# A change to a kernel

A Trainium2 kernel in raw Bass. Each change is traced through the code before it is run; then its result is given, and at the end why.

## The inputs

From the reference program:

~~~python
D_MODEL = 1024
BATCH = 1
SEQ = 256
DEPTH = 1
CHUNK = 64
PLE_DIM = 256
BRANCH_WIDTH = D_MODEL // 2
N_BRANCH = 4
SG_BLOCK = 128
SG_GROUPS = 4
SG_WIDTH = BRANCH_WIDTH
GLA_HEADS = 4
GLA_DK = 64
GLA_DV = BRANCH_WIDTH // GLA_HEADS
GLA_RANK = 16
GLA_TAU = 16.0
ATT_HEADS = 8
ATT_HD = BRANCH_WIDTH // ATT_HEADS
ATT_BAND = 9
MAX_REL = 256
REL_TABLE = CHUNK + MAX_REL
CONV_WIDTH = BRANCH_WIDTH
CONV_K = 31
D_FF = 4 * D_MODEL
EPS = 1e-6
NEG_INF = -1e30
IN_SPLITS = (SG_WIDTH, SG_WIDTH,
             GLA_HEADS * GLA_DK, GLA_HEADS * GLA_DK, GLA_HEADS * GLA_DV, GLA_HEADS * GLA_DV, GLA_RANK,
             ATT_HEADS * ATT_HD, ATT_HEADS * ATT_HD, ATT_HEADS * ATT_HD,
             CONV_WIDTH, CONV_WIDTH)
IN_COLS = 2 * SG_WIDTH + 2 * GLA_HEADS * GLA_DK + 2 * GLA_HEADS * GLA_DV + GLA_RANK + 3 * ATT_HEADS * ATT_HD + 2 * CONV_WIDTH
M_HEADS = 4
M_HEAD_DIM = 128
M_WIDTH = M_HEADS * M_HEAD_DIM
M_CONV = 4
M_CHUNK = 64
A_HEADS = 8
A_HEAD_DIM = 64
N_MOD = 6
def setup_inputs(seed=0):
    out = dict(first_inputs(seed))
    for name, value in second_inputs(seed + 1).items():
        if name != "x":
            out[name + "_2"] = value
    return out
def setup_inputs(seed=0):
    import zlib
    import numpy as np
    out = dict(_drawn_inputs(seed))
    spreads = {}
    factors = {'sg_ln_g': 4.262,
     'sg_ln_b': 8.0,
     'gla_b_a': 4.42,
     'gla_norm_g': 3.788,
     'conv_dw_b': 4.11,
     'conv_ln_g': 3.356,
     'conv_ln_b': 8.0,
     'b_gate': 8.0,
     'norm3_g': 8.0,
     'b_ple_gate': 8.0,
     'ada_b_2': 2.75,
     'norm1_g_2': 8.0,
     'norm2_g_2': 8.0,
     'normf_g_2': 26.611,
     'conv_b_2': 175.21,
     'm_norm_g_2': 31.552}
    for name, (base, spread) in spreads.items():
        noise = np.random.default_rng([zlib.crc32(name.encode()), seed]).standard_normal(out[name].shape)
        drawn = base * np.exp(spread * noise) if base else spread * noise
        out[name] = jnp.asarray(drawn.astype(out[name].dtype))
    for name, factor in factors.items():
        out[name] = (out[name] * factor).astype(out[name].dtype)
    return out
~~~

## The kernel

This version passes the check below. Parts that the changes do not touch are left out, as marked.

~~~python
from contextlib import ExitStack
import numpy as np
import concourse.bass as bass
from concourse import mybir
F32 = mybir.dt.float32
F32R = mybir.dt.float32r
I32 = mybir.dt.int32
ALU = mybir.AluOpType
ACT = mybir.ActivationFunctionType
AXX = mybir.AxisListType.X
D = 1024
T = 256
KD = 8
# ... lines 14 to 16 left out
EPS = 1e-6
# ... lines 18 to 88 left out
    off, at = {}, 0
# ... lines 90 to 119 left out
def slab_ends():
    out, u = {}, 0
    for name, (kind, w, lead, c0, m, K) in zip(NAMES, plan()):
# ... lines 123 to 127 left out
        else:
            u += m // 128 * K
# ... lines 130 to 135 stand in the diff
    "sg": ([14, 14], [8, 11, 12, 15, 16, 22, 24, 25, 26], [9, 23, 24]),
    "gla": ([19, 25, 28, 30, 32, 32, 34, 39], [20, 22, 24, 27, 29, 31, 36, 38, 41, 43],
            [20, 21, 22, 25, 33, 34, 37, 39, 42]),
    "att": ([n for h in range(4) for n in (44 + 6 * h, 48 + 6 * h, 50 + 6 * h)],
            [n for h in range(4) for n in (45 + 6 * h, 47 + 6 * h, 51 + 6 * h)],
# ... lines 141 to 151 stand in the diff
    "rope": [186, 188, 190, 192],
    "att2": [n for h in range(4) for n in (196 + 5 * h, 197 + 5 * h, 199 + 5 * h)] + [215],
# ... lines 154 to 159 left out
    def up(self, *name, by=1):
        self.n += by
        for each in (name if isinstance(name[0], tuple) else (name,)):
            self.value[each] = self.n
        return self.h, by
    def at(self, *name):
        return self.h, self.value[name] if self.fixed else 0
# ... lines 167 to 171 left out
    def wait_ge(self, h, value):
        if self.seen.get(h.name, 0) < value:
            self.seen[h.name] = value
            self.engine.wait_ge(h, value)
# ... lines 176 to 180 left out
def build(nc, A, out):
    ctx = ExitStack()
    COFF, NCOL = columns()
    PLAN = dict(zip(NAMES, plan()))
# ... lines 185 to 187 left out
    for name, after in STEPS.items():
        for of, each in zip(steps, after if isinstance(after, tuple) else (after,) * 3):
# ... lines 190 to 195 stand in the diff
        every = []
        def signals(names):
            of = [Signal(ctx.enter_context(nc.semaphore(name))) for name in names.split()]
            every.extend(of)
            return of
# ... lines 201 to 203 left out
        cols = sb("cols", [128, NCOL])
        mats = sb("mats", [128, NMAT])
        ones = sb("ones", [128, 128])
        cosT = sb("cosT", [128, T])
        sinT = sb("sinT", [128, T])
        H = sb("H", [128, KD, T])
        Ahi = sb("Ahi", [128, KD, T], F32R)
        Alo = sb("Alo", [128, KD, T], F32R)
        mod = sb("mod", [128, 48])
        modg = sb("modg", [128, 24])
        shb = sb("shb", [128, 8])
        t512 = [sb(f"t512_{i}", [128, 512]) for i in range(2)]
        nrm = sb("nrm", [128, 5 * T])
        acc, aw, std = nrm[:, 0:T], nrm[:, T:2 * T], nrm[:, 2 * T:3 * T]
        rbc, rbc2 = nrm[:, 3 * T:4 * T], nrm[:, 4 * T:5 * T]
        hv = [t512[i][:, j * T:(j + 1) * T] for i in range(2) for j in range(2)]
        banks = [ctx.enter_context(nc.psum_tensor(f"bank{i}", [128, 512], F32)) for i in range(8)]
        p1 = ExitStack()
        s1 = lambda name, shape, dt=F32: sb(name, shape, dt, p1)
        TB = s1("TB", [128, 8, 384])
        bc1 = s1("bc1", [128, 1792])
        sgw = s1("sgw", [128, 4, 128])
        wa2 = s1("wa2", [16, 256])
        gates = s1("gates", [128, 8, T])
        merged = s1("merged", [128, 8, T])
        u_t = merged[:, 0:4, :]
# ... lines 230 to 235 stand in the diff
        gq = s1("gq", [128, 2, T])
        gr = s1("gr", [128, 4, T])
        aT = nrm[:, 0:T]
        la = s1("la", [128, 2, 256])
        lb = s1("lb", [128, 2, 256])
        aq = s1("aq", [128, 4, T])
        ak = s1("ak", [128, 4, T])
        av = s1("av", [128, 2, 512])
# ... lines 244 to 250 stand in the diff
        P1 = s1("P1", [128, 2, 384])
        stat2 = s1("stat2", [128, 16])
        p1.close()
        p2 = ExitStack()
# ... lines 255 to 271 stand in the diff
        s3 = lambda name, shape, dt=F32: sb(name, shape, dt, p3)
# ... lines 273 to 279 left out
        ifg = s3("ifg", [128, T])
# ... lines 281 to 311 left out
        ident = mat("I")
        pairv = lambda b: b[:, :].rearrange("p (j t) -> p j t", j=2)
        flat = lambda t, p: t[:, 2 * p:2 * p + 2, :].rearrange("p a t -> p (a t)")
        half = lambda j: slice(j * T, (j + 1) * T)
# ... lines 316 to 320 left out
        x_in = signals("x0 x1 x2 x3")
        ar_in = signals("ar0 ar1 ar2")
        g1_in, cols_in, mats_in, bc1_in, sgw_in, wa2_in, tb_in, pos_in, pT_in, bc2_in, stored = signals(
            "g1 cols_l mats_l bc1_l sgw_l wa2_l tb_l pos_l pT_l bc2_l stored")
        hi, lo_v, mm, drained_s, drained_v = signals("hi lo_v mm drained_s drained_v")
        sq, added, summed, root, rstd = signals("sq added summed root rstd")
        ones_v, pad_g, sgm_g, tbm_g, mpad_g = signals("ones_v pad_g sgm_g tbm_g mpad_g")
        xh_s, xh_v = signals("xh_s xh_v")
        xa_m, xa_s, xa_v = signals("xa_m xa_s xa_v")
        xb_m, xb_s, xb_v = signals("xb_m xb_s xb_v")
# ... lines 331 to 334 left out
        emb_s, emb_v, emb_m = signals("emb_s emb_v emb_m")
        conv_v, conv_s, conv_pe = signals("conv_v conv_s conv_pe")
        sg_v, sg_s, sg_pe = signals("sg_v sg_s sg_pe")
        gla_v, gla_s, gla_pe = signals("gla_v gla_s gla_pe")
        att_v, att_s, att_pe = signals("att_v att_s att_pe")
# ... lines 340 to 346 stand in the diff
        ml_v, ml_s, ml_pe, rope_v, rope_pe = signals("ml_v ml_s ml_pe rope_v rope_pe")
        mo_s, gab_s, merge2_v, merge2_s = signals("mo_s gab_s merge2_v merge2_s")
        zg_v, zg_s, fg_s, out_v = signals("zg_v zg_s fg_s out_v")
# ... lines 350 to 356 left out
        def sync_program(sp):
            w = Waiting(sp)
            def load_slab(s):
                if s >= NRAW:
                    w.wait_ge(*hi.at(s - NRAW))
                    w.wait_ge(*low(s - NRAW))
                sp.dma_start(raw[:, s % NRAW, :], A["stream"][s]).then_inc(*raw_in[s % NRAW].up(s, by=16))
            def fetch(n):
# ... lines 365 to 371 stand in the diff
                fetch(1)
                for n in range(48):
                    fetch(n + 2)
                    yield
            tasks = {"ada": ada()}
            def load_x(p):
                sp.dma_start(H[:, 2 * p:2 * p + 2, :], A["xT"][:, 2 * p:2 * p + 2, :]).then_inc(*x_in[p].up("in", by=16))
            load_x(0)
# ... lines 380 to 385 stand in the diff
            load_slab(2)
            sp.dma_start(cols[:, 8:NCOL], A["cols"][:, 8:NCOL]).then_inc(*cols_in.up("in", by=16))
            load_slab(3)
            load_slab(4)
            sp.dma_start(mats[:, :], A["mats"]).then_inc(*mats_in.up("in", by=16))
            for s in range(5, 7):
                load_slab(s)
            for name in NAMES:
                if name == "gq":
                    sp.dma_start(TB[:, :, :], A["TB"]).then_inc(*tb_in.up("in", by=16))
                if name == "ff1":
                    w.wait_ge(*mm.at("wo", 3))
                    sp.dma_start(posi, A["pos"]).then_inc(*pos_in.up("in", by=16))
# ... lines 399 to 405 stand in the diff
                        continue
# ... lines 407 to 413 stand in the diff
                        sp.dma_start(bc1[:, :], A["bc1"]).then_inc(*bc1_in.up("in", by=16))
                        sp.dma_start(sgw[:, :, :], A["sgw"]).then_inc(*sgw_in.up("in", by=16))
                        sp.dma_start(wa2[:, :], A["wa2"]).then_inc(*wa2_in.up("in", by=16))
            for p in range(4):
                w.wait_ge(*out_v.at(p))
                sp.dma_start(out[:, 2 * p:2 * p + 2, :], H[:, 2 * p:2 * p + 2, :]).then_inc(*stored.up(p, by=16))
            w.wait_ge(*stored.at(3))
        def tensor_program(pe):
            w = Waiting(pe)
            def total(tag, b):
                w.wait_ge(*ones_v.at("set"))
                w.wait_ge(*added.at(tag, 3))
                pe.matmul(banks[b][:, 0:T], ones[:, :], acc, start=True, stop=True).then_inc(*summed.up(tag))
            def r1():
                w.wait_ge(*ones_v.at("set"))
                w.wait_ge(*added.at("r1", 3))
                for tt in range(2):
                    for j in range(2):
                        i = pe.matmul(banks[5][:, tt:tt + 1], t512[0][:, j * T + tt * 128:j * T + tt * 128 + 128],
                                      ones[:, 0:1], start=j == 0, stop=j == 1)
                i.then_inc(*summed.up("r1c"))
                for j in range(2):
                    i = pe.matmul(banks[3][:, 0:T], ones[:, :], t512[0][:, half(j)], start=j == 0, stop=j == 1)
                i.then_inc(*summed.up("r1"))
                yield
            def conv():
                w.wait_ge(*att_v.at("lo", 3))
                for ct in range(4):
                    w.wait_ge(*conv_v.at("tap", 30, ct))
                    i = pe.matmul(banks[3][:, 0:T], ones[:, :], cv[:, ct, :], start=ct == 0, stop=ct == 3)
                i.then_inc(*conv_pe.up("mean"))
                yield
                w.wait_ge(*conv_s.at("sq"))
                for ct in range(4):
                    i = pe.matmul(banks[3][:, 0:T], ones[:, :], ypad[:, ct, 0:T], start=ct == 0, stop=ct == 3)
                i.then_inc(*conv_pe.up("var"))
# ... lines 450 to 515 left out
            def att():
                for hp in range(4):
# ... lines 518 to 531 left out
                    for hf in range(2):
                        b, sp = banks[6 + hf], pbuf[hf][0]
# ... lines 534 to 541 left out
                    if hp:
                        w.wait_ge(*att_v.at("lo", hp - 1))
                    for hf in range(2):
                        h, pt = 2 * hp + hf, pbuf[hf][1]
                        o = banks[3][64 * hf:64 * hf + 64, 0:T]
                        w.wait_ge(*att_s.at("p", hp, hf))
                        pe.matmul(o, av[:, 0, h * 64:(h + 1) * 64], pt[:, 0:256], start=True, stop=False,
                                  skip_group_check=True)
                        pe.matmul(o[:, 128:256], av[:, 1, h * 64:(h + 1) * 64], pt[:, 256:384], start=False,
# ... lines 551 to 571 stand in the diff
                for tt in range(2):
                    i = pe.transpose(banks[3][:, tt * 128:tt * 128 + 128], ifg[:, tt * 128:(tt + 1) * 128], ident)
                i.then_inc(*ifg_pe.up("t"))
                for _ in range(4):
# ... lines 576 to 581 left out
            def mlstm():
# ... lines 583 to 626 left out
            def rope():
                for p in range(4):
                    b = banks[5 + p % 2]
                    w.wait_ge(*drained("aqk", p))
                    if p >= 2:
                        w.wait_ge(*rope_v.at("m", p - 2))
                    for j in range(2):
                        i = pe.matmul(b[:, j * T:(j + 1) * T], mat("RT"), a8[:, 2 * p + j, :], start=True, stop=True)
                    i.then_inc(*rope_pe.up(p))
                    yield
            def att2():
                for hp in range(4):
# ... lines 639 to 652 left out
                    for hf in range(2):
                        b, sp = banks[5 + hf], pbuf2[hf][0]
# ... lines 655 to 662 left out
                    else:
                        w.wait_ge(*root.at("A"))
                    for hf in range(2):
# ... lines 666 to 668 left out
                        pe.matmul(o, av2[:, 0, h * 64:(h + 1) * 64], pt[:, 0:256], start=True, stop=False,
                                  skip_group_check=True)
# ... lines 671 to 677 stand in the diff
                    w.wait_ge(*xh_v.at(k))
                    return Yhi[1 + k // 4][:, k % 4, :], Ylo[1 + k // 4][:, k % 4, :]
                if name == "br0":
                    w.wait_ge(*sg_s.at("hi", k // 2))
                    w.wait_ge(*sg_v.at("lo", k // 2))
                    return Yhi[0][:, k, :], Ylo[0][:, k, :]
                if name == "br1":
                    w.wait_ge(*gla_s.at("hi", k))
# ... lines 686 to 798 left out
            for name in NAMES[1:]:
                kind, _, _, _, m, K = PLAN[name]
                if kind == "T":
                    bs = [bank(name, tt) for tt in range(2)]
                    for k in range(K):
                        xh, xl = ready(name, k)
                        wh, wl = weights(m // 128)
                        for tt in range(2):
# ... lines 807 to 811 left out
                            if of:
                                i.then_inc(*mm.up(*of))
# ... lines 814 to 817 left out
                for p in range(-(-m // 2)):
                    nt = min(2, m - 2 * p)
                    b = bank(name, p)
# ... lines 821 to 827 stand in the diff
                        os = [b[:, half(j)] for j in range(2)]
                    for k in range(K):
                        xh, xl = ready(name, k)
                        for j in range(nt):
# ... lines 832 to 839 left out
                            if of:
                                i.then_inc(*mm.up(*of))
                            if u % SLAB == 0 and not last:
# ... lines 843 to 850 stand in the diff
                if name == "ple":
                    total("r3", 3)
                if name == "dn":
                    total("r5", 3)
        def vector_program(v):
# ... lines 856 to 866 left out
            def add_squares(tag, p, t):
                w.wait_ge(*sq.at(tag, p))
                if p:
                    w.wait_ge(*added.at(tag, p - 1))
                    v.tensor_tensor(acc, acc, t[:, 0:T], ALU.add).then_inc(*added.up(tag, p, 0))
                    w.wait_ge(*added.at(tag, p, 0))
                    v.tensor_tensor(acc, acc, t[:, T:2 * T], ALU.add).then_inc(*added.up((tag, p)))
                else:
                    v.tensor_tensor(acc, t[:, 0:T], t[:, T:2 * T], ALU.add).then_inc(*added.up((tag, p)))
            def reciprocal(tag, dst):
                w.wait_ge(*root.at(tag))
                v.reciprocal(dst, std).then_inc(*rstd.up(tag))
# ... lines 879 to 907 left out
            def r1():
                w.wait_ge(*root.at("r1c"))
                v.reciprocal(stat[:, 10:12], stat[:, 8:10]).then_inc(*rstd.up("r1c"))
                reciprocal("r1", rbc)
                yield
            def xa():
                w.wait_ge(*rstd.at("r1"))
                yield from split_x(lambda k: col("n1g", k), rbc, xa_m, xa_s, xa_v,
                                   lambda k: Ahi[:, k, :], lambda k: Alo[:, k, :])
# ... lines 917 to 925 left out
                            v.tensor_scalar(o, y, c, col("cb", ct), ALU.mult, ALU.add).then_inc(*conv_v.up("tap", j, ct))
# ... lines 927 to 973 left out
                        v.tensor_tensor(ov, bv, bias, ALU.add).then_inc(*sg_v.up("add", gp, n))
# ... lines 975 to 1069 left out
            def att():
                w.wait_ge(*tbm_g.at("set"))
                for hp in range(4):
                    scores(hp, 4, pbuf, stat2, lambda h: TB[:, h, :], att_v, att_s, att_pe)
                    yield
                    weigh(hp, pbuf, stat2, att_v, att_s)
                    yield
                    w.wait_ge(*att_s.at("hi", hp))
                    v.tensor_tensor(Ylo[1][:, hp, :], banks[3][:, 0:T], Yhi[1][:, hp, :].bitcast(F32), ALU.subtract
                                    ).then_inc(*att_v.up("lo", hp))
                    yield
            def att2():
                for hp in range(4):
                    scores(hp, 5, pbuf2, stat3, lambda h: mat("CM", 384), att2_v, att2_s, att2_pe)
                    yield
                    weigh(hp, pbuf2, stat3, att2_v, att2_s)
                    yield
                    yield
                    w.wait_ge(*att2_s.at("hi", hp))
                    v.tensor_tensor(Yalo[:, hp, :], t512[1 - hp % 2][:, 0:T], Yahi[:, hp, :].bitcast(F32),
                                    ALU.subtract).then_inc(*att2_v.up("lo", hp))
            def trig():
# ... lines 1092 to 1099 left out
                for dst, shift in ((sinT, 0.0), (cosT, hp)):
# ... lines 1101 to 1117 left out
                    w.wait_ge(*trig_v.at("top", shift))
                    v.tensor_scalar(o, o, -3.1415925, None, ALU.max).then_inc(*trig_v.up("angle", shift))
# ... lines 1120 to 1143 stand in the diff
                for i, (sc, gn) in enumerate(((8, "m1g"), (32, "m2g"))):
                    o = modg[:, 8 * i:8 * i + 8]
# ... lines 1146 to 1157 stand in the diff
            def x4():
# ... lines 1159 to 1167 stand in the diff
                                           op0=ALU.mult, op1=ALU.mult).then_inc(*res_v.up("fin", k))
                    if k % 2:
                        yield
            def mconv():
                w.wait_ge(*mpad_g.at("set"))
# ... lines 1173 to 1296 left out
            def rope():
                for p in range(4):
# ... lines 1299 to 1312 left out
                    if p < 2:
                        w.wait_ge(*rope_v.at("sum", p))
# ... lines 1315 to 1321 stand in the diff
                                              in1=hi_[:, k, 0:T].bitcast(F32), op0=ALU.mult, op1=ALU.subtract)
            def gain(tag, p, of):
                w.wait_ge(*(drained_v if tag == "wo" else res_v).at(tag, p))
# ... lines 1325 to 1327 left out
            def ahead(tag, p, g, hi_, lo_):
                w.wait_ge(*(drained_v if tag == "wo2" else res_v).at(tag, p))
                for k in (2 * p, 2 * p + 1):
                    w.wait_ge(*ah_s.at(tag, k))
                    scaled_low(k, g(k), hi_, lo_).then_inc(*ah_v.up((tag, k)))
            def shift(tag, src, hi_, lo_):
                for c in (T, T + 1):
                    w.wait_ge(*shift_s.at(tag, c))
# ... lines 1336 to 1355 stand in the diff
                if name == "br0":
# ... lines 1357 to 1407 left out
            def after_pair(name, p, b):
# ... lines 1409 to 1442 left out
                elif name == "pg":
                    t = araw[:, p % 3, 0:512]
                    w.wait_ge(*mm.at(name, p))
                    w.wait_ge(*rstd.at("r3"))
# ... lines 1447 to 1460 stand in the diff
                elif name == "mv":
                    w.wait_ge(*mm.at(name, p))
                    w.wait_ge(*bc2_in.at("in"))
                    v.tensor_tensor(mv[:, p, :], b[:, :], bc2[:, :], ALU.add).then_inc(*drained_v.up((name, p)))
                elif name == "pa":
                    w.wait_ge(*mm.at(name, p))
# ... lines 1467 to 1501 left out
            def after(name):
                if name == "ff1":
                    w.wait_ge(*emb_s.at("hi"))
# ... lines 1505 to 1520 stand in the diff
                    fin_b(1)
                if name == "pm":
                    shift("wo2", mod[:, 24:32], hi0, lo0)
# ... lines 1524 to 1552 left out
            v.tensor_tensor(t512[0][:, :], t512[0][:, :], t512[1][:, :], ALU.add).then_inc(*added.up("r1", 1))
            w.wait_ge(*sq.at("r1", 3))
            v.tensor_tensor(scr[:, 0:512], scr[:, 0:512], scr[:, 512:1024], ALU.add).then_inc(*added.up("r1", 2))
            w.wait_ge(*added.at("r1", 2))
            v.tensor_tensor(t512[0][:, :], t512[0][:, :], scr[:, 0:512], ALU.add).then_inc(*added.up("r1", 3))
# ... lines 1558 to 1570 left out
        def scalar_program(a):
# ... lines 1572 to 1581 left out
            def square(tag, p, t):
                a.activation(t, H[:, 2 * p:2 * p + 2, :], ACT.Square).then_inc(*sq.up((tag, p)))
# ... lines 1584 to 1612 left out
            def xa():
                yield from split_x(xa_m, xa_s, lambda k: Ahi[:, k, :])
# ... lines 1615 to 1690 left out
            def att():
                for hp in range(4):
                    exps(hp, pbuf, stat2, att_v, att_s)
                    yield
                    turned(hp, 6, pbuf, att_s, att_pe)
                    yield
                    w.wait_ge(*att_pe.at("o", hp, 1))
                    a.activation(Yhi[1][:, hp, :], banks[3][:, 0:T], ACT.Copy).then_inc(*att_s.up("hi", hp))
                    yield
            def att2():
                for hp in range(4):
# ... lines 1702 to 1707 left out
                    if hp >= 2:
                        w.wait_ge(*att2_v.at("lo", hp - 2))
                    w.wait_ge(*att2_pe.at("o", hp, 1))
                    a.activation(t, banks[7][:, 0:T], ACT.Identity, bias=col("bav", hp)).then_inc(*att2_s.up("o", hp))
                    w.wait_ge(*att2_s.at("o", hp))
# ... lines 1713 to 1736 stand in the diff
            def mconv():
                for p in range(4):
                    yield
                    yield
                    w.wait_ge(*mqk_v.at(p, 3, 1))
                    m = mqk[:, 2 * p:2 * p + 2, :]
                    a.activation(m, m, ACT.Silu).then_inc(*mqk_s.up(p))
                    yield
            def ifg_task():
                w.wait_ge(*ifg_v.at("ift"))
                a.activation(lf[:, :, :], ift[:, :, 4:8], ACT.Abs).then_inc(*ifg_s.up("abs"))
                yield
                w.wait_ge(*ifg_s.at("abs"))
                a.activation(lf[:, :, :], lf[:, :, :], ACT.Exp, scale=-1.0).then_inc(*ifg_s.up("exp"))
                yield
                w.wait_ge(*ifg_s.at("exp"))
                a.activation(lf[:, :, :], lf[:, :, :], ACT.Ln, bias=1.0).then_inc(*ifg_s.up("ln"))
                yield
            def mlstm():
                for hp in range(2):
# ... lines 1757 to 1775 left out
                    for i in range(2):
                        w.wait_ge(*ml_pe.at("n", hp, i))
                        a.activation(hsc[:, i, 0, :], banks[3 + i][:, 0:T], ACT.Sqrt, scale=1.0 / 128, bias=col("eps")
                                     ).then_inc(*ml_s.up("root", hp, i))
                    yield
                    for i in range(2):
                        h = 2 * hp + i
                        w.wait_ge(*ml_v.at("y", h))
# ... lines 1784 to 1790 stand in the diff
                for k in (2 * p, 2 * p + 1):
                    a.activation(Ahi[:, k, :], H[:, k, :], ACT.Copy, scale=col(of, k)).then_inc(*ga_s.up((tag, k)))
            def ahead(tag, p, g, hi_):
                w.wait_ge(*(drained_v if tag == "wo2" else res_v).at(tag, p))
                w.wait_ge(*mod_v.at("gg"))
                for k in (2 * p, 2 * p + 1):
                    a.activation(hi_[:, k, 0:T], H[:, k, :], ACT.Copy, scale=g(k)).then_inc(*ah_s.up((tag, k)))
# ... lines 1798 to 1813 left out
            def after_pair(name, p, b):
# ... lines 1815 to 1863 left out
                elif name == "ple":
                    w.wait_ge(*emb_v.at("lo"))
                    copied(name, p, b[:, :], ple[:, pair, :], ACT.Copy)
                elif name == "pg":
                    t = araw[:, p % 3, 0:512]
                    w.wait_ge(*drained_v.at(name, p))
                    for j in range(2):
# ... lines 1871 to 1879 stand in the diff
                    a.activation(std, banks[6][:, 0:T], ACT.Sqrt, scale=1.0 / D, bias=col("eps2")
                                 ).then_inc(*aw_s.up("root"))
                elif name == "mq1":
                    w.wait_ge(*mm.at(name, p))
# ... lines 1884 to 1926 left out
            def after(name):
# ... lines 1928 to 1959 left out
                if name == "zu0":
# ... lines 1961 to 1967 left out
                    a.activation(flat(Uhi, 0), sg_[:, 0, :], ACT.Copy).then_inc(*xu_s.up(0))
                if name == "dn":
                    square_root("r5", 3)
            def first_high(k):
                w.wait_ge(*x_in[k // 2].at("in"))
# ... lines 1973 to 1979 stand in the diff
                c = slice(q * 512, q * 512 + 512)
                w.wait_ge(*first_in[q].at("in"))
                a.activation(whi[:, 0, c], raw[:, 0, c], ACT.Copy).then_inc(*hi.up(("half", q), (q - 1,)))
# ... lines 1983 to 2001 left out
        def gpsimd_program(g):
            w = Waiting(g)
            g.memset(ypad[:, :, 0:30], 0.0).then_inc(*pad_g.up("set"))
            w.wait_ge(*pad_g.at("set"))
            w.wait_ge(*sgw_in.at("in"))
            g.memset(sgw[64:128, :, 0:64], 0.0).then_inc(*sgm_g.up("set"))
            w.wait_ge(*sgm_g.at("set"))
            w.wait_ge(*tb_in.at("in"))
            g.memset(TB[0:64, :, 64:128], NEG).then_inc(*tbm_g.up("first"))
            w.wait_ge(*tbm_g.at("first"))
# ... lines 2012 to 2018 stand in the diff
        for program, _ in programs:
# ... lines 2020 to 2081 left out
    half = 32
# ... lines 2083 to 2127 left out
    A = {n: nc.dram_tensor("in_" + n, a.shape, mybir.dt.from_np(a.dtype), kind="ExternalInput").ap()
         for n, a in arrays.items()}
# ... lines 2130 to 2134 left out
~~~

## The check

Each version is built for the chip and then run in the instruction-level simulator with its race detector on. The run must end, and the outputs must be finite and agree with the reference within bounds. A version can fail by a data race, a semaphore race, a deadlock, NaN or inf, wrong values, a read of memory that it has not written, or a refusal by the build. The simulator fills memory that was never written with NaN and refuses most reads of bytes that still belong to an earlier tile. The race detector takes semaphore waits and drains, with what follows from them, as order. Queue order serves between TensorE's matmuls and transposes, except in the row-tile case below; on another engine it does not order a compute instruction's write after an earlier compute instruction's read, whatever the distance. It also counts as data races, when nothing orders them, two engines on one PSUM bank and 32-partition quadrant, reads included; two matmuls from different row tiles of one tiling mode into one bank and quadrant; and two Pool instructions in which different Q7 cores both read or both write the same 16 partitions, the cores being counted from each operand's start partition. A wait on an engine's compute instruction covers its earlier compute instructions. Most reads of SBUF or PSUM bytes last written under another tensor's name are refused, padding included.

## Change 1, to the kernel above

~~~diff
--- before.py
+++ after.py
@@ -130,6 +130,9 @@
             if u % SLAB == 0:
                 out[name, 0] = out[name, 1] = u // SLAB - 1
     return out
+ADA = [66, 68, 70, 72, 74, 77, 79, 81] + [97 + i * 13 // 10 for i in range(40)]
+ADA_T = [ADA[8 * b + 7] + 1 for b in range(6)]
+ADA_V = sorted(ADA + [n + 1 for n in ADA_T] + [ADA[47] + 4])
 STEPS = {
     "r1": ([3], [4], [3, 5]),
     "xa": ([], [5, 6, 7, 8, 9], [5, 6, 7, 8]),
@@ -141,11 +144,12 @@
             [n for h in range(4) for n in (45 + 6 * h, 48 + 6 * h, 50 + 6 * h)]),
     "conv": ([73, 77], [*(n for n in range(18, 72) if n not in (36, 41, 63, 64)), 75, 79, 80, 81, 82, 83],
              [73, 75, 77, 79, 80, 81, 82]),
-    "trig": [98, 100, 102, 104, 106, 108],
-    "ada": [97 + b + b // 4 for b in range(48)] + [157, 158, 159, 160, 160.5, 161, 161.5],
-    "r2": [98, 99, 100],
+    "trig": ([], [98, 100, 102, 104, 106, 108], [104, 110]),
+    "ada": (ADA_T, ADA_V, [58]),
+    "r2": ([98], [100, 101], [98]),
     "xb": [172, 173, 174, 174],
-    "final": [179, 182, 185, 188, 191],
+    "A": ([181], [177, 178, 180, 184], [175, 178, 179, 182]),
+    "final": ([], [185, 187, 189, 191], []),
     "mconv": [*range(175, 187)],
     "ifg": [181, 182, 183, 184, 186],
     "mlstm": [186, 187, 189, 192, 193, 194, 200, 201, 202, 204, 207, 208, 209, 209],
@@ -190,6 +194,9 @@
             for n in each:
                 of.setdefault(n, []).append(name)
     pe_steps, v_steps, s_steps = steps
+    sp_steps = {}
+    for n in ADA:
+        sp_steps.setdefault(n, []).append("ada")
     with ctx:
         def sb(name, shape, dt=F32, c=ctx):
             return c.enter_context(nc.sbuf_tensor(name, shape, dt))
@@ -230,6 +237,7 @@
         vt = merged[:, 4:8, :].rearrange("p (a b) t -> p a (b t)", a=2)
         Yhi = [s1(f"Yhi{i}", [128, 4, T], F32R) for i in range(3)]
         Ylo = [s1(f"Ylo{i}", [128, 4, T], F32R) for i in range(3)]
+        St = s1("St", [128, 4, 2, 128])
         Zhi, Zlo = (Yhi[1], Yhi[2]), (Ylo[1], Ylo[2])
         gk = s1("gk", [128, 2, 256])
         gv = s1("gv", [128, 2, 512])
@@ -244,7 +252,6 @@
         ypad = s1("ypad", [128, 4, 30 + T])
         cv = s1("cv", [128, 4, T])
         cg = s1("cg", [128, 4, T])
-        St = s1("St", [128, 4, 2, 128])
         dec = s1("dec", [128, 2, 4])
         stat = s1("stat", [128, 16])
         scr = s1("scr", [128, 1024])
@@ -255,17 +262,19 @@
         s2 = lambda name, shape, dt=F32: sb(name, shape, dt, p2)
         Fhi = s2("Fhi", [128, 32, T], F32R)
         Flo = s2("Flo", [128, 32, T], F32R)
-        aacc = s2("aacc", [128, 6 * D])
+        Bhi = s2("Bhi", [128, 2, T], F32R)
         araw = s2("araw", [128, 3, 1024])
-        csil = s2("csil", [128, 8])
-        Bhi = s2("Bhi", [128, 2, T], F32R)
+        aacc0 = s2("aacc0", [128, 1024])
+        aacc1 = s2("aacc1", [128, 1024])
         Blo = s2("Blo", [128, 2, T], F32R)
         ple = s2("ple", [128, 8, T])
         ftmp = s2("ftmp", [128, 512])
         p2.close()
         posi, ki = ple[:, 0, :].bitcast(I32), ple[:, 1, :].bitcast(I32)
         ang, kf, pT = ple[:, 2, :], ple[:, 3, :], ple[:, 4:6, :]
-        g2 = modg[:, 16:24]
+        g2, csil = modg[:, 16:24], shb
+        aacc = (aacc0, aacc1)
+        aw2 = nrm[:, 0:2 * T]
         xb_ = Fhi[:, :, :].rearrange("p a t -> p (a t)")[:, 0:16 * (T + 2)].rearrange("p (h k t) -> p h k t", h=2, k=8)
         hib, lob = xb_[:, 0], xb_[:, 1]
         p3 = ExitStack()
@@ -340,7 +349,7 @@
         att2_v, att2_s, att2_pe = signals("att2_v att2_s att2_pe")
         gate_s, merge_v, merge_s = signals("gate_s merge_v merge_s")
         res_v, trig_v, trig_s = signals("res_v trig_v trig_s")
-        ada_v, ada_s, ada_pe, mod_v = signals("ada_v ada_s ada_pe mod_v")
+        ada_v, ada_s, ada_pe, mod_v, mod_s = signals("ada_v ada_s ada_pe mod_v mod_s")
         r2_v, aw_v, aw_pe, aw_s, rb_v = signals("r2_v aw_v aw_pe aw_s rb_v")
         shift_s, shift_v, mqk_v, mqk_s = signals("shift_s shift_v mqk_v mqk_s")
         fin_v, fin_s, ifg_v, ifg_s, ifg_pe = signals("fin_v fin_s ifg_v ifg_s ifg_pe")
@@ -365,7 +374,11 @@
                 if n < 48:
                     if n >= 3:
                         w.wait_ge(*ada_v.at(n - 3))
-                    sp.dma_start(araw[:, n % 3, :], A["ada"][n // 6, :, (n % 6) * 1024:(n % 6) * 1024 + 1024]
+                    else:
+                        w.wait_ge(*gla_s.at("hi", 3))
+                        w.wait_ge(*gla_v.at("lo", 3))
+                        w.wait_ge(*gla_pe.at("o", 1))
+                    sp.dma_start(araw[:, n % 3, :], A["ada"][n % 8, :, (n // 8) * 1024:(n // 8) * 1024 + 1024]
                                  ).then_inc(*ar_in[n % 3].up(n, by=16))
             def ada():
                 fetch(0)
@@ -380,6 +393,8 @@
             for q in range(2):
                 c = slice(q * 512, q * 512 + 512)
                 sp.dma_start(raw[:, 0, c], A["stream"][0][:, c]).then_inc(*first_in[q].up("in", by=16))
+                if q == 0:
+                    load_x(1)
             load_slab(1)
             load_x(2)
             load_x(3)
@@ -399,7 +414,7 @@
                     sp.dma_start(pT, A["pT"]).then_inc(*pT_in.up("in", by=16))
                 if name == "mq0":
                     w.wait_ge(*mm.at("pg", 3))
-                    w.wait_ge(*added.at("A", 3))
+                    w.wait_ge(*aw_v.at(3))
                     sp.dma_start(bc2[:, :], A["bc2"]).then_inc(*bc2_in.up("in", by=16))
                 for what, n in EVENTS[name]:
                     if what == "pair":
@@ -407,7 +422,7 @@
                     for s in ((7, 8) if n == 1 else (n + 7,)):
                         if n >= 1 and n == int(n) and s < NS:
                             load_slab(int(s))
-                    for task in v_steps.get(n, ()):
+                    for task in sp_steps.get(n, ()):
                         if task in tasks:
                             next(tasks[task], None)
                     if n == 7:
@@ -551,21 +566,26 @@
                                   stop=True, skip_group_check=True).then_inc(*att_pe.up("o", hp, hf))
                     yield
             def ada():
-                for _ in range(48):
-                    yield
-                for g in range(12):
-                    b = banks[4 + g % 4]
-                    w.wait_ge(*ada_v.at(42 + g // 2))
-                    if g >= 4:
-                        w.wait_ge(*ada_v.at("red", g - 4))
-                    for j in range(4):
-                        c = (4 * g + j) * 128
-                        i = pe.transpose(b[:, j * 128:(j + 1) * 128], aacc[:, c:c + 128], ident)
-                    i.then_inc(*ada_pe.up(g))
-                    if g % 2:
-                        yield
+                for cb in range(6):
+                    w.wait_ge(*mats_in.at("in"))
+                    w.wait_ge(*ada_v.at(8 * cb + 7))
+                    if cb:
+                        w.wait_ge(*ada_v.at("red", cb - 1))
+                    else:
+                        w.wait_ge(*att_s.at("p", 3, 1))
+                    for j in range(8):
+                        i = pe.transpose(banks[6 + j // 4][:, j % 4 * 128:j % 4 * 128 + 128],
+                                         aacc[cb % 2][:, j * 128:j * 128 + 128], ident)
+                    i.then_inc(*ada_pe.up(cb))
+                    yield
             def r2():
                 total("r2", 3)
+                yield
+            def normed():
+                w.wait_ge(*added.at("A", 3))
+                for j in range(2):
+                    i = pe.matmul(banks[7][:, 0:T], ones[:, :], t512[0][:, half(j)], start=j == 0, stop=j == 1)
+                i.then_inc(*summed.up("A"))
                 yield
             def ifg_task():
                 w.wait_ge(*drained("mif", 0))
@@ -671,7 +691,7 @@
                         pe.matmul(o[:, 128:256], av2[:, 1, h * 64:(h + 1) * 64], pt[:, 256:384], start=False,
                                   stop=True, skip_group_check=True).then_inc(*att2_pe.up("o", hp, hf))
             tasks = {"r1": r1(), "conv": conv(), "sg": sg(), "gla": gla(), "att": att(), "ada": ada(), "r2": r2(),
-                     "ifg": ifg_task(), "mlstm": mlstm(), "rope": rope(), "att2": att2()}
+                     "A": normed(), "ifg": ifg_task(), "mlstm": mlstm(), "rope": rope(), "att2": att2()}
             def ready(name, k):
                 if name in UNNORMED:
                     w.wait_ge(*xh_s.at(k))
@@ -821,7 +841,7 @@
                     if wide:
                         second = 5 if (name, p) in (("mq0", 1), ("zu0", 0)) else 4
                         os = [b[:, 0:T + 2], banks[second][:, 0:T + 2]]
-                        w.wait_ge(*(ada_v.at("red", 11) if name == "mq0" else ml_s.at("root", 1, 1)))
+                        w.wait_ge(*(ada_v.at("red", 5) if name == "mq0" else ml_s.at("root", 1, 1)))
                         if name == "zu0":
                             w.wait_ge(*att2_s.at("p", 3, 0))
                     else:
@@ -843,8 +863,9 @@
                                 tick()
                     if (name, p) == ("mq0", 0):
                         w.wait_ge(*aw_v.at(3))
-                        pe.matmul(banks[6][:, 0:T], ones[:, :], aw, start=True, stop=True).then_inc(*aw_pe.up("aw"))
-                        total("A", 7)
+                        for j in range(2):
+                            i = pe.matmul(banks[6][:, 0:T], ones[:, :], aw2[:, half(j)], start=j == 0, stop=j == 1)
+                        i.then_inc(*aw_pe.up("aw"))
                     if (name, p) == ("zg0", 0):
                         total("r4", 3)
                     tick()
@@ -1120,24 +1141,27 @@
                     yield
             def ada():
                 w.wait_ge(*ada_s.at("c"))
-                for n in range(48):
-                    k, cb, i = n // 6, n % 6, n % 3
-                    o = aacc[:, cb * 1024:(cb + 1) * 1024]
-                    w.wait_ge(*ar_in[i].at(n))
-                    if k == 0:
-                        v.tensor_scalar(o, araw[:, i, :], csil[:, k:k + 1], None, ALU.mult).then_inc(*ada_v.up(n))
-                    else:
-                        w.wait_ge(*ada_v.at(n - 6))
-                        v.scalar_tensor_tensor(out=o, in0=araw[:, i, :], scalar=csil[:, k:k + 1], in1=o,
-                                               op0=ALU.mult, op1=ALU.add).then_inc(*ada_v.up(n))
-                    yield
-                for g in range(12):
-                    w.wait_ge(*ada_pe.at(g))
-                    v.tensor_reduce(mod[:, 4 * g:4 * g + 4], banks[4 + g % 4][:, :].rearrange("p (a c) -> p a c", a=4),
-                                    AXX, ALU.add).then_inc(*ada_v.up("red", g))
-                    if g % 2:
+                for cb in range(6):
+                    for k in range(8):
+                        n, o = 8 * cb + k, aacc[cb % 2][:, :]
+                        w.wait_ge(*ar_in[n % 3].at(n))
+                        if k == 0:
+                            if cb >= 2:
+                                w.wait_ge(*ada_pe.at(cb - 2))
+                            elif cb:
+                                w.wait_ge(*mm.at("wo", 3))
+                            v.tensor_scalar(o, araw[:, n % 3, :], csil[:, k:k + 1], None, ALU.mult).then_inc(*ada_v.up(n))
+                        else:
+                            w.wait_ge(*ada_v.at(n - 1))
+                            v.scalar_tensor_tensor(out=o, in0=araw[:, n % 3, :], scalar=csil[:, k:k + 1], in1=o,
+                                                   op0=ALU.mult, op1=ALU.add).then_inc(*ada_v.up(n))
                         yield
-                w.wait_ge(*ada_v.at("red", 11))
+                        if cb and k == 0:
+                            reduce_block(cb - 1)
+                            yield
+                reduce_block(5)
+                yield
+                w.wait_ge(*ada_v.at("red", 5))
                 v.tensor_tensor(mod[:, :], mod[:, :], cols[:, COFF["adab"]:COFF["adab"] + 48], ALU.add
                                 ).then_inc(*mod_v.up("mod"))
                 w.wait_ge(*mod_v.at("mod"))
@@ -1146,12 +1170,26 @@
                     v.tensor_scalar(o, mod[:, sc:sc + 8], 1.0, None, ALU.add).then_inc(*mod_v.up("one", i))
                     w.wait_ge(*mod_v.at("one", i))
                     v.tensor_tensor(o, o, cols[:, COFF[gn]:COFF[gn] + 8], ALU.mult).then_inc(*mod_v.up("gain", i))
+                fg = cols[:, COFF["fg"]:COFF["fg"] + 8]
+                w.wait_ge(*mod_v.at("gain", 0))
+                v.tensor_tensor(modg[:, 0:8], modg[:, 0:8], fg, ALU.mult).then_inc(*mod_v.up("gg"))
+                yield
+            def reduce_block(cb):
+                w.wait_ge(*ada_pe.at(cb))
+                for j in range(2):
+                    i = v.tensor_reduce(mod[:, 8 * cb + 4 * j:8 * cb + 4 * j + 4],
+                                        banks[6 + j][:, :].rearrange("p (a c) -> p a c", a=4), AXX, ALU.add)
+                i.then_inc(*ada_v.up("red", cb))
             def r2():
-                yield
+                fg = cols[:, COFF["fg"]:COFF["fg"] + 8]
+                v.tensor_tensor(g2, fg, fg, ALU.mult).then_inc(*mod_v.up("fg2"))
+                w.wait_ge(*mod_v.at("fg2"))
+                v.tensor_scalar(g2, g2, EPS, None, ALU.add).then_inc(*mod_v.up("g2"))
                 reciprocal("r2", rbc)
                 yield
                 w.wait_ge(*rstd.at("r2"))
                 v.tensor_tensor(rbc2, rbc, rbc, ALU.mult).then_inc(*r2_v.up("sq"))
+                yield
             def xb():
                 w.wait_ge(*rb_v.at("rb"))
                 yield from split_shifted(lambda k: modg[:, k:k + 1], lambda k: mod[:, k:k + 1], rbc2, xb_m, xb_s, xb_v)
@@ -1159,9 +1197,18 @@
                 w.wait_ge(*rstd.at("r4"))
                 yield from split_shifted(lambda k: modg[:, 8 + k:9 + k], lambda k: mod[:, 24 + k:25 + k], rbc,
                                          x4_m, x4_s, x4_v)
+            def normed():
+                w.wait_ge(*sq.at("A", 1))
+                v.tensor_tensor(t512[0][:, :], t512[0][:, :], t512[1][:, :], ALU.add).then_inc(*added.up("A", 1))
+                yield
+                for p in (2, 3):
+                    w.wait_ge(*added.at("A", p - 1))
+                    w.wait_ge(*sq.at("A", p))
+                    v.tensor_tensor(t512[0][:, :], t512[0][:, :], t512[1][:, :], ALU.add).then_inc(*added.up("A", p))
+                    yield
+                reciprocal("A", rbc)
+                yield
             def final():
-                reciprocal("A", rbc)
-                yield
                 w.wait_ge(*rstd.at("A"))
                 for k in range(8):
                     v.scalar_tensor_tensor(out=H[:, k, :], in0=H[:, k, :], scalar=col("fg", k), in1=rbc,
@@ -1315,7 +1362,7 @@
                         v.tensor_scalar(a, a, 0.125, None, ALU.mult).then_inc(*rope_v.up("done", p))
                     yield
             tasks = {"r1": r1(), "xa": xa(), "conv": conv(), "sg": sg(), "gla": gla(), "att": att(), "trig": trig(), "ada": ada(),
-                     "r2": r2(), "xb": xb(), "final": final(), "mconv": mconv(), "ifg": ifg_task(), "mlstm": mlstm(),
+                     "r2": r2(), "xb": xb(), "A": normed(), "final": final(), "mconv": mconv(), "ifg": ifg_task(), "mlstm": mlstm(),
                      "rope": rope(), "att2": att2(), "x4": x4()}
             def scaled_low(k, g, hi_, lo_, tile=None):
                 return v.scalar_tensor_tensor(out=lo_[:, k, 0:T], in0=H[:, k if tile is None else tile, :], scalar=g,
@@ -1336,20 +1383,14 @@
                     v.tensor_tensor(lo_[:, :, c], src, hi_[:, :, c].bitcast(F32), ALU.subtract
                                     ).then_inc(*shift_v.up(tag, c))
             def weighted(p):
-                t = araw[:, p % 2, 512:1024]
-                w.wait_ge(*sq.at("A", p))
-                for j in range(2):
-                    k = 2 * p + j
-                    if k:
-                        w.wait_ge(*aw_v.at("k", k - 1))
-                        i = v.scalar_tensor_tensor(out=aw, in0=t[:, half(j)], scalar=g2[:, k:k + 1], in1=aw,
-                                                   op0=ALU.mult, op1=ALU.add)
+                if p:
+                    w.wait_ge(*sq.at("aw", p))
+                    if p > 1:
+                        w.wait_ge(*aw_v.at(p - 1))
                     else:
-                        w.wait_ge(*mod_v.at("g2"))
                         w.wait_ge(*summed.at("r3"))
-                        i = v.tensor_scalar(aw, t[:, half(j)], g2[:, k:k + 1], None, ALU.mult)
-                    i.then_inc(*aw_v.up(("k", k), (p,)))
-                add_squares("A", p, t)
+                    v.tensor_tensor(aw2, araw[:, 0, 512:1024] if p == 1 else aw2, araw[:, p % 2, 512:1024], ALU.add
+                                    ).then_inc(*aw_v.up(p))
             def gate_pair(name, p, b):
                 g, mg = gates[:, 2 * p:2 * p + 2, :], merged[:, 2 * p:2 * p + 2, :]
                 w.wait_ge(*gate_s.at(name[2], p // 2))
@@ -1447,14 +1488,17 @@
                     for j in range(2):
                         i = v.tensor_tensor(t[:, half(j)], b[:, half(j)], rbc, ALU.mult)
                     i.then_inc(*drained_v.up((name, p)))
+                    if p:
+                        ahead("pg", p - 1, lambda k: modg[:, k:k + 1], hib, lob)
+                        weighted(p - 1)
                     w.wait_ge(*emb_s.at("pg", p))
                     v.tensor_tensor(ple[:, pair, :], ple[:, pair, :], t.rearrange("p (j t) -> p j t", j=2), ALU.mult
                                     ).then_inc(*emb_m.up(p))
                     w.wait_ge(*emb_m.at(p))
                     v.tensor_tensor(H[:, pair, :], H[:, pair, :], ple[:, pair, :], ALU.add).then_inc(*res_v.up(name, p))
-                    ahead("pg", p, lambda k: modg[:, k:k + 1], hib, lob)
-                    if p:
-                        weighted(p - 1)
+                    if p == 3:
+                        ahead("pg", p, lambda k: modg[:, k:k + 1], hib, lob)
+                        weighted(p)
                 elif (name, p) == ("mq0", 0):
                     w.wait_ge(*aw_s.at("root"))
                     v.reciprocal(rbc2, std).then_inc(*rb_v.up("rb"))
@@ -1505,16 +1549,7 @@
                     v.tensor_tensor(Blo[:, :, :], pT, Bhi[:, :, :].bitcast(F32), ALU.subtract).then_inc(*emb_v.up("lo"))
                 if name == "ple":
                     reciprocal("r3", rbc)
-                    fg = cols[:, COFF["fg"]:COFF["fg"] + 8]
-                    v.tensor_tensor(g2, fg, fg, ALU.mult).then_inc(*mod_v.up("fg2"))
-                    w.wait_ge(*mod_v.at("fg2"))
-                    v.tensor_scalar(g2, g2, EPS, None, ALU.add).then_inc(*mod_v.up("g2"))
-                    w.wait_ge(*mod_v.at("gain", 1))
-                    v.tensor_tensor(modg[:, 0:8], modg[:, 0:8], fg, ALU.mult).then_inc(*mod_v.up("gg"))
-                    w.wait_ge(*mod_v.at("gg"))
                     shift("pg", mod[:, 0:8], hib, lob)
-                if name == "pg":
-                    weighted(3)
                 if name == "mq0":
                     next(tasks["xb"], None)
                     fin_b(0)
@@ -1713,24 +1748,30 @@
                     a.activation(Yahi[:, hp, :], t, ACT.Copy).then_inc(*att2_s.up("hi", hp))
             def trig():
                 for dst, shift, name in ((sinT, 0.0, "sin"), (cosT, float(np.float32(np.pi / 2)), "cos")):
-                    yield
-                    yield
                     w.wait_ge(*trig_v.at("angle", shift))
                     a.activation(dst[:, :], dst[:, :], ACT.Sin).then_inc(*trig_s.up(name))
                     yield
             def ada():
-                w.wait_ge(*mm.at("wo", 3))
                 a.activation(csil[:, :], cols[:, COFF["c"]:COFF["c"] + 8], ACT.Silu).then_inc(*ada_s.up("c"))
                 yield
             def r2():
-                yield
                 square_root("r2", 3)
+                w.wait_ge(*mod_v.at("g2"))
+                a.activation(g2, g2, ACT.Sqrt).then_inc(*mod_s.up("g2"))
                 yield
             def xb():
                 yield from split_shifted(lambda k: mod[:, k:k + 1], xb_m, xb_s)
             def x4():
                 yield from split_shifted(lambda k: mod[:, 24 + k:25 + k], x4_m, x4_s)
-            def final():
+            def normed():
+                w.wait_ge(*xb_v.at(7))
+                square("A", 0, t512[0][:, :])
+                square("A", 1, t512[1][:, :])
+                yield
+                for p in (2, 3):
+                    w.wait_ge(*added.at("A", p - 1))
+                    square("A", p, t512[1][:, :])
+                    yield
                 w.wait_ge(*rb_v.at("rb"))
                 square_root("A", 7)
                 yield
@@ -1784,7 +1825,7 @@
                         a.activation(Ymhi[:, h, :], hsc[:, i, 1, :], ACT.Copy).then_inc(*ml_s.up("hi", h))
                     yield
             tasks = {"r1": r1(), "xa": xa(), "conv": conv(), "sg": sg(), "gla": gla(), "att": att(), "trig": trig(), "ada": ada(),
-                     "r2": r2(), "xb": xb(), "final": final(), "mconv": mconv(), "ifg": ifg_task(), "mlstm": mlstm(),
+                     "r2": r2(), "xb": xb(), "A": normed(), "mconv": mconv(), "ifg": ifg_task(), "mlstm": mlstm(),
                      "att2": att2(), "x4": x4()}
             def gain(tag, p, of):
                 w.wait_ge(*(drained_v if tag == "wo" else res_v).at(tag, p))
@@ -1871,9 +1912,13 @@
                         i = a.activation(t[:, half(j)], t[:, half(j)], ACT.Sigmoid, bias=col("bple", 2 * p + j))
                     i.then_inc(*emb_s.up("pg", p))
                     ahead("pg", p, lambda k: modg[:, k:k + 1], hib)
+                    w.wait_ge(*mod_s.at("g2"))
                     if p >= 2:
-                        w.wait_ge(*added.at("A", p - 2))
-                    square("A", p, araw[:, p % 2, 512:1024])
+                        w.wait_ge(*aw_v.at(p - 1))
+                    for j in range(2):
+                        i = a.activation(araw[:, p % 2, 512 + j * T:512 + (j + 1) * T], H[:, 2 * p + j, :], ACT.Square,
+                                         scale=g2[:, 2 * p + j:2 * p + j + 1])
+                    i.then_inc(*sq.up("aw", p))
                 elif (name, p) == ("mq0", 0):
                     w.wait_ge(*rstd.at("r3"))
                     w.wait_ge(*aw_pe.at("aw"))
@@ -1973,7 +2018,8 @@
                 a.activation(Yhi[1 + k // 4][:, k % 4, :], H[:, k, :], ACT.Copy, scale=col("n1g", k)
                              ).then_inc(*xh_s.up(k))
             a.dma_start(cols[:, 0:8], A["cols"][:, 0:8]).then_inc(*g1_in.up("in", by=16))
-            a.dma_start(H[:, 2:4, :], A["xT"][:, 2:4, :]).then_inc(*x_in[1].up("in", by=16))
+            w.wait_ge(*ones_v.at("set"))
+            a.activation(stat[:, 14:15], ones[:, 0:1], ACT.Copy)
             w.wait_ge(*g1_in.at("in"))
             for q in range(2):
                 first_high(q)
@@ -2012,7 +2058,7 @@
             g.memset(TB[0:64, :, 320:384], NEG).then_inc(*tbm_g.up("set"))
             w.wait_ge(*tbm_g.at("set"))
             w.wait_ge(*mm.at("pg", 3))
-            w.wait_ge(*added.at("A", 3))
+            w.wait_ge(*aw_v.at(3))
             g.memset(mpad[:, :, 0:3], 0.0).then_inc(*mpad_g.up("set"))
         programs = ((sync_program, nc.sync), (tensor_program, nc.tensor), (vector_program, nc.vector),
                     (scalar_program, nc.scalar), (gpsimd_program, nc.gpsimd))
~~~

### Trace

**Step 1, the hunks in order.**
- Step tables: `ADA`, `ADA_T`, `ADA_V` are new. "trig", "ada", "r2" and "final" are retimed, and "A" is new. `sp_steps` drives the sync queue.
- p1 allocation: `St` moves ahead of `gk`.
- p2 allocation: `Bhi` moves before `araw`; `aacc` becomes `aacc0`/`aacc1`; `csil` aliases `shb`; `aw2` is `nrm[:, 0:512]`.
- Signals: `mod_s` is added.
- Sync: `fetch` waits on gla signals for n < 3 and is reindexed to column block n // 8, row block n % 8. `load_x(1)` moves to this queue.
- bc2 DMA and the `mpad` memset: both now wait `aw_v.at(3)`.
- Tensor: six transpose groups go to banks 6 and 7, `normed` uses bank 7, and `aw2` is summed in two halves into bank 6.
- Vector: `ada` is block-major with `reduce_block`; `r2` builds `g2`; `normed` is new; `weighted` and the "pg" pair are reordered.
- Scalar: trig, ada, r2 and `normed` are retimed, weighted squares use `scale=g2`, and a small warm-up Copy goes to `stat[:, 14:15]`.

**Step 2, addresses.** Do the early `araw` and `aacc0` writes land on live p1 data? Bytes per partition, relative to the start of the phase:
- p1: TB 0–12288, bc1 to 19456, sgw to 21504, wa2 to 22528, gates to 30720, merged to 38912, Yhi to 51200, Ylo to 63488, St to 67584, gk to 69632, gv to 73728, gq to 75776, gr to 79872, la to 81920, lb to 83968, aq to 88064.
- p2: Fhi to 32768, Flo to 65536, Bhi to 67584, araw to 79872, aacc0 to 83968, aacc1 to 88064.

So `araw` covers exactly gk, gv, gq, gr; `aacc0` covers la, lb; `aacc1` covers aq. The first three DMAs wait `gla_s.at("hi", 3)`, `gla_v.at("lo", 3)` and `gla_pe.at("o", 1)`, and `aacc0`'s first write follows through `ar_in`. The gla body is left out, so whether these cover its last reads is not visible; the placement matches them. `aacc1` over `aq` needs attention to have finished, and its first write is guarded by `w.wait_ge(*mm.at("wo", 3))`.

**Step 3, the sync loop.** Its first resume, at 66, issues fetches 0, 1 and 2. The resume at 68 issues fetch 3 after `ada_v.at(0)`; 70, 72, 74 and 77 give 4, 5, 6 and 7. At 79 fetch 8 waits `ada_v.at(5)`, which vector produces at 77. `load_slab(n + 7)` precedes the task in each event, so slabs stay ahead. Nothing closes a cycle among fetches 0 to 8.

**Step 4, the vector schedule against the generator.** Does each resume reach the part its step was made for? `ADA` starts 66, 68, 70, 72, 74, 77, 79, 81, then 97, 98, 99, 100, 102, 103, 104, 106, 107. `ADA_T[0]` = 82 and `ADA_T[1]` = 107. Hence `ADA_V` starts 66, 68, 70, 72, 74, 77, 79, 81, 83, 97, 98.

The generator yields 48 times for products, 5 times for in-loop reductions, once after `reduce_block(5)` and once at the end: 55. `ADA_V` has 48 + 6 + 1 = 55, so the total agrees.

The order is another matter. Resumes 1 to 8 (66 to 81) perform n = 0 to 7. With cb = 0, `if cb and k == 0` is false, so there is no reduction. Resume 9, at step 83, enters cb = 1, k = 0: n = 8. `reduce_block(0)` comes only after that product's yield, so it runs at resume 10, step 97. The entry 83, which is `ADA_T[0] + 1`, is where a reduction of block 0 would follow the transpose at 82, but it runs the first product of block 1.

A middle boundary behaves differently. `ADA[16]` = 107 performs n = 16, and `ADA_T[1] + 1` = 108 performs `reduce_block(1)`. Only the first boundary, with its gap from 81 to 97, is shifted.

**Step 5, what resume 9 waits for.** At step 83 the lines are `w.wait_ge(*ar_in[n % 3].at(n))` with n = 8, met by step 3, then `elif cb: w.wait_ge(*mm.at("wo", 3))`. Is wo's last pair possible while vector stands at step 83?

Sizes place wo. The input projection has 5136 columns, about 40 tiles by 8 K blocks, or 320 units. A slab is 1024 columns, 8 units, so this is about 40 slabs, which fits attention starting at step 44. Four branches, taking each as a 1024-wide gate (8 slabs) and a 512-deep product (4 slabs), make 48 more: about 88. Then wo with 64 units takes 8, ending near 97. The tables agree: r2's total, which sums squares of wo's result, sits at 98 on the tensor queue. The exact `NAMES` are left out.

**Step 6, does tensor need vector beyond 83?** Conv's last vector entry is also 83. "conv" precedes "ada" in `STEPS`, so at 83 conv's piece is issued and then vector stops in ada. Conv's branch product uses conv's finished values, and its results must then be gated and added into `merged` by vector's `gate_pair`, later in vector's stream. wo contracts `merged`. Therefore `mm` for wo 3 needs vector instructions placed behind the wait for `mm` of wo 3. The body of `gate_pair` is partly omitted, but its first line names `gates` and `merged`, and it belongs to the vector program.

Could scalar or gpsimd perform those merges? The printed gpsimd program only does memsets; scalar has a `merge_s` signal, yet `gate_pair` itself is vector's. Bank reuse would also need vector's drains. The cycle is vector at 83 → mm wo 3 → merged → vector after 83. No semaphore timing escapes it, because the value is fixed and `Waiting` emits a real wait.

**Step 7, the tensor side of ada.** The transpose at 82 waits `ada_v.at(7)` and `att_s.at("p", 3, 1)`, both earlier, so tensor passes it and later starves. Transposes of 128 × 128 fp32 write 512 columns per bank, which fits 2 KiB. That part is sound.

**Step 8, remaining places, briefly.**
- `csil` in `shb` is read until n = 47. `shift` for "wo2" comes after `pm`; whether the omitted `shift` body for "pg" writes `shb` before n = 47 is not printed.
- Scalar's Silu at 58 no longer waits on wo and needs `cols` loaded; an earlier `cols_in` wait on scalar is not visible.
- In "pg", `weighted(0)` does nothing, `weighted(1)` waits `sq` aw 1, and scalar's p = 2 square waits `aw_v.at(1)`, issued on vector after the p = 2 product. Scalar's p = 2 sigmoid needs only that earlier product, so no cycle forms.
- Scalar's `normed` writes t512 after `xb_v.at(7)`, and added/sq alternate for p = 2, 3.
- The `stat[:, 14:15]` write has no printed reader, and `ones` is waited for.

**Step 9, weighing.** The possible order gaps in omitted code are uncertain. The stall at vector step 83 follows on every schedule: the ninth resume executes n = 8 and waits for a product that depends on vector's later merges. The forecast is that the run stops with vector waiting on `mm`, tensor waiting on merged data, and the other queues behind them.

Verdict before the run: it deadlocks (chance of passing: 6 in 100).

### Result

The version deadlocked.

~~~text
DeadlockException: Deadlock detected!
simulate(): machine quiescent with 53 timeline(s) still parked — deadlock:
  core 0 I-10167: parked on SemWait { wait: SyncWait { sync_type: semaphore, id: 127, ant_name: Some("mm"), wait_mode: sem_ge_imm, wait_value: Some(101), wait_reg: None }, receive_overhead_ns: 7 }
  core 0 I-12304: parked on SemWait { wait: SyncWait { sync_type: semaphore, id: 179, ant_name: Some("merge_v"), wait_mode: sem_ge_imm, wait_value: Some(9), wait_reg: None }, receive_overhead_ns: 8 }
  core 0 I-13455: parked on SemWait { wait: SyncWait { sync_type: semaphore, id: 127, ant_name: Some("mm"), wait_mode: sem_ge_imm, wait_value: Some(177), wait_reg: None }, receive_overhead_ns: 8 }
[cut]
~~~

## Trying a fix

Steps 4 to 6 found it: `mm` 177 is likely vector's `wo` 3, `merge_v` 9 a merge behind it; the list is cut. Block 0 must be reduced before n = 8. Scalar's `r2` at 98 similarly waits for vector's `g2` at 100, likely another cycle, so its root moves to 101.

~~~diff
--- before.py
+++ after.py
@@ -147,5 +147,5 @@
     "trig": ([], [98, 100, 102, 104, 106, 108], [104, 110]),
     "ada": (ADA_T, ADA_V, [58]),
-    "r2": ([98], [100, 101], [98]),
+    "r2": ([98], [100, 101], [98, 101]),
     "xb": [172, 173, 174, 174],
     "A": ([181], [177, 178, 180, 184], [175, 178, 179, 182]),
@@ -1143,4 +1143,7 @@
                 w.wait_ge(*ada_s.at("c"))
                 for cb in range(6):
+                    if cb == 1:
+                        reduce_block(0)
+                        yield
                     for k in range(8):
                         n, o = 8 * cb + k, aacc[cb % 2][:, :]
@@ -1157,5 +1160,5 @@
                                                    op0=ALU.mult, op1=ALU.add).then_inc(*ada_v.up(n))
                         yield
-                        if cb and k == 0:
+                        if cb > 1 and k == 0:
                             reduce_block(cb - 1)
                             yield
@@ -1757,4 +1760,5 @@
             def r2():
                 square_root("r2", 3)
+                yield
                 w.wait_ge(*mod_v.at("g2"))
                 a.activation(g2, g2, ACT.Sqrt).then_inc(*mod_s.up("g2"))
~~~

Resume 9 at 83 now needs only the transposes of 82, and n = 8 with its `wo` wait falls at 97, where the older version already waited for `wo` 3. The count stays 55. Scalar's `g2` root follows its operand and precedes the `pg` squares. The remaining risk is a race or stale read over aliased `shb`, `araw` or the banks in left-out code, which the deadlock would have hidden. Chance of passing: 75 in 100.

The patched version passed the check.

The pass confirms the cure: the wait for `wo` stands at 97. "`mm` 177 is likely vector's" is likely false: gpsimd's `w.wait_ge(*mm.at("pg", 3))` fits 177, vector's wait 101. "must be reduced before n = 8" is too strong: n = 8 with its `wo` wait must leave 83, and moving entry 83 to 97 should do that too, though it was not run. The `r2` cycle was a guess at left-out lines, its hunks not proven alone and perhaps more order than needed. The version was not run on a chip.

## Why change 1 failed

The deciding rule comes from the code: an engine's later instructions cannot meet a wait that stands before them. Before the change, vector's first ada wait, on `ada_s`, stood at 97, and scalar waited there for `wo` before its Silu, so vector was not held back at 83. The Trainium skill's hang page names an unsatisfiable set of semaphore waits as a usual cause of hangs, so a chip would hang too.

The trace in hindsight. The forecast before the first run was right, and steps 4 to 6 decided it. Step 5 placed `wo` by an estimate over unprinted `NAMES`, and step 6 relied on `gate_pair`, partly omitted; the parked waits on `mm` and `merge_v` support both. Steps 2 and 8 left open the gla reads, the `shb` writer and the `cols` wait; the patched version keeps those lines and passes. The trace did not examine scalar's wait on `mod_v.at("g2")` at 98 against vector's 100; whether that alone would stall was not run.

To carry over. When a generator's resumes are driven by a merged step list, pair each entry with the yield it actually reaches, especially where the list has a gap, and check that every wait reached there is met without later instructions of the same engine.
